# A change to a kernel

A Trainium2 kernel in Tile. Each change is traced through the code before it is run; then its result is given, and at the end why.

## The inputs

From the reference program:

~~~python
D_MODEL = 1024
BATCH = 1
SEQ = 1024
DEPTH = 2
N_MIXERS = 2
N_HEADS = 16
HEAD_DIM = D_MODEL // N_HEADS
CONV_WIDTH = 3
BRANCHES = ((128, 1), (512, 4), (2048, 16))
NUM_BUCKETS = 32
MAX_DISTANCE = 2048
D_FF = ((8 * D_MODEL // 3 + 255) // 256) * 256
EPS = 1e-6
NEG_INF = -1e30
kernel_name = "hybrid_shortconv_dilated_attn_swiglu"
_drawn_inputs = setup_inputs
def setup_inputs(seed: int = 0) -> dict:
    key = jax.random.key(seed)
    ks = jax.random.split(key, 14)
    n_conv = (DEPTH + 1) // 2
    n_attn = DEPTH // 2
    f32 = jnp.float32
    nrm = lambda k, shape, scale: jax.random.normal(k, shape, f32) * scale
    return {
        "x": nrm(ks[0], (BATCH, SEQ, D_MODEL), 1.0),
        "mix_norm": 1.0 + nrm(ks[1], (DEPTH, D_MODEL), 0.05),
        "ffn_norm": 1.0 + nrm(ks[2], (DEPTH, D_MODEL), 0.05),
        "final_norm": 1.0 + nrm(ks[3], (D_MODEL,), 0.05),
        "conv_w_in": nrm(ks[4], (n_conv, D_MODEL, 3 * D_MODEL), D_MODEL ** -0.5),
        "conv_kernel": nrm(ks[5], (n_conv, CONV_WIDTH, D_MODEL), CONV_WIDTH ** -0.5),
        "conv_w_out": nrm(ks[6], (n_conv, D_MODEL, D_MODEL), D_MODEL ** -0.5),
        "attn_w_qkv": nrm(ks[7], (n_attn, D_MODEL, 3 * D_MODEL), D_MODEL ** -0.5),
        "attn_w_out": nrm(ks[8], (n_attn, D_MODEL, D_MODEL), D_MODEL ** -0.5),
        "rel_bias": nrm(ks[9], (NUM_BUCKETS, N_HEADS), 0.2),
        "ffn_w_gate": nrm(ks[10], (DEPTH, D_MODEL, D_FF), D_MODEL ** -0.5),
        "ffn_w_up": nrm(ks[11], (DEPTH, D_MODEL, D_FF), D_MODEL ** -0.5),
        "ffn_w_down": nrm(ks[12], (DEPTH, D_FF, D_MODEL), D_FF ** -0.5),
    }
def setup_inputs(seed=0):
    import zlib
    import numpy as np
    out = dict(_drawn_inputs(seed))
    spreads = {}
    factors = {'rel_bias': 3.245}
    for name, (base, spread) in spreads.items():
        noise = np.random.default_rng([zlib.crc32(name.encode()), seed]).standard_normal(out[name].shape)
        drawn = base * np.exp(spread * noise) if base else spread * noise
        out[name] = __import__('jax').numpy.asarray(drawn.astype(out[name].dtype))
    for name, factor in factors.items():
        out[name] = (out[name] * factor).astype(out[name].dtype)
    return out
~~~

## The kernel

This version passes the check below. Parts that the changes do not touch are left out, as marked.

~~~python
import math
from itertools import chain
from contextlib import ExitStack
import numpy as np
import concourse.bass as bass
import concourse.tile as tile
from concourse import bass_isa, mybir
from concourse._compat import with_exitstack
F32 = mybir.dt.float32
F32R = mybir.dt.float32r
AF = mybir.ActivationFunctionType
ALU = mybir.AluOpType
PSUM = bass.MemoryType.PSUM
DRAM = bass.MemoryType.DRAM
S = 1024
# ... lines 16 to 18 left out
KT = D // 128
FT = DF // 128
HALF = 512
NPAIR = H // 2
EPS = 1e-6
NEG = -1e30
NBUCKET = 32
MAXDIST = 2048
WINOGRAD = (1, 2, 6, 5, 7, 3, 4)
DEEP, DEEPER = (2, 4), 10
def paired(pairs, chunk, tiles):
    order = [f for c in range(0, pairs, chunk) for a in range(2) for f in range(2 * c + a, 2 * (c + chunk), 2)]
    return order + list(range(2 * pairs, tiles))
# ... lines 32 to 38 stand in the diff
AO = 5
DEEP_ORDER = (1, 2, 5, 6, 7, 3, 4)
A1, E1 = 23, 31
A2, E2 = 95, 7
N1, N2 = A1 * E1, A2 * E2
L1 = 15 * A1 + 16
L2 = 3 * A2 + 64
G0 = N1
G3 = G0 + N2
NG = G3 + 64
def t5_bucket(dist):
    exact = NBUCKET // 2
    df = np.maximum(dist, 1).astype(np.float32)
# ... lines 52 to 72 left out
def trunk(ctx: ExitStack, tc: tile.TileContext, x, gains_in, cwi, ck, cwo, wqkv, wo, relb,
          wg, wu, wd, oneh, ident, out):
    nc = tc.nc
    consts = ctx.enter_context(tc.tile_pool(name="consts", bufs=1))
    pages = ctx.enter_context(tc.tile_pool(name="pages", bufs=1))
# ... lines 78 to 80 left out
    def page(name, dt=F32):
        return pages.tile([128, 1024], dt, name=name, tag="page", bufs=PAGES)
    scope = {}
    def half_page(name, dt=F32):
        return scope["pool"].tile([128, 512], dt, name=name, tag="half", bufs=scope["halves"])
    def bank():
        return psum.tile([128, 512], F32, name="bank", tag="bank")
    def half(h):
        return slice(h * HALF, (h + 1) * HALF)
# ... lines 90 to 92 left out
    ones = consts.tile([128, 128], F32)
# ... lines 94 to 97 left out
    def split(src, dst=None, eng=nc.vector):
        w = src.shape[1]
        if dst is None:
            if w <= HALF:
                t = page("w", F32R)
                dst = t[:, :w], t[:, HALF:HALF + w]
            else:
                dst = page("w_hi", F32R)[:, :w], page("w_lo", F32R)[:, :w]
        hi, lo = dst
        nc.scalar.activation(hi, src, AF.Copy)
        eng.tensor_tensor(out=lo, in0=src, in1=hi, op=ALU.subtract)
        return hi, lo
    raw_src, raw_tile, raw_state = [], {}, [0]
    ops, made, op_state = [], {}, [0, 0]
    combos, raw_base, sums_of = {}, {}, {}
    def load_raw(upto):
        while raw_state[0] < min(upto + 1, len(raw_src)):
            i = raw_state[0]
            raw_tile[i] = page("raw")
            nc.sync.dma_start(raw_tile[i][:, :raw_src[i].shape[1]], raw_src[i])
            raw_state[0] += 1
    def get_raw(i, ahead=2):
        load_raw(i + ahead)
        return raw_tile[i]
    def ensure(upto):
        while op_state[0] < min(upto + 1, len(ops)):
            key = ops[op_state[0] + 1][0] if op_state[0] + 1 < len(ops) else None
            if key in sums_of:
                sums_of.pop(key)()
            made[op_state[0]] = ops[op_state[0]][1]()
            op_state[0] += 1
    def take(key, ahead=1):
        i = op_state[1]
        assert ops[i][0] == key, (ops[i][0], key)
        ensure(i + ahead)
        op_state[1] += 1
        return made.pop(i)
    def add_slab(key, src):
        i = len(raw_src)
        raw_src.append(src)
        ops.append((key, lambda: split(get_raw(i)[:, :src.shape[1]])))
    def add_pair(u, rows, w, eng, upto, low=()):
        t = {}
        def combo(a, b, op):
            c = half_page("combo")[:, :w]
            eng.tensor_tensor(out=c, in0=a, in1=b, op=op)
            return c
        def raw(m, n, h):
            load_raw(upto(m))
            return raw_tile[rows[n]][:, h * w:h * w + w]
        def summed(m):
            if m not in t:
                if m == 7:
                    t[7] = combo(raw(7, 0, 0), raw(7, 1, 0), ALU.subtract)
                elif m == 3:
                    t[3] = combo(raw(3, 0, 1), t[6], ALU.subtract)
                else:
                    t[5] = combo(raw(6, 1, 0), raw(6, 1, 1), ALU.add)
                    t[6] = combo(t[5], raw(6, 0, 0), ALU.subtract)
            return t[m]
        def part(m):
            if m in (1, 2, 4):
                src = raw(m, *{1: (0, 0), 2: (0, 1), 4: (1, 1)}[m])
            else:
                src = summed(m) if m == 6 else (summed(m), t.pop(m))[0]
            return split(src, None, nc.vector)
        combos[u] = summed
        sums_of.update({("m", u, m): lambda m=m: summed(m) for m in (6, 7, 3)})
        return {m: (("m", u, m), lambda m=m: part(m)) for m in WINOGRAD}
    def add_deep(unit, key, u, rows, upto):
        sums, shared = {m: {} for m in DEEP}, {}
        def block(m, v, h):
            return raw_tile[rows[v][m // 4]][:, HALF + h * 256:HALF + h * 256 + 256]
        def sums_of(j, m):
            t, x = sums[m], lambda v, h: block(m, v, h)
            for i, a, b, op in ((5, (1, 0), (1, 1), ALU.add), (6, 5, (0, 0), ALU.subtract),
# ... lines 174 to 182 left out
        def part(i):
            load_raw(upto(i))
            w = page("w", F32R)
            return [split(source(m, i), (w[:, j * HALF:j * HALF + 256], w[:, j * HALF + 256:j * HALF + HALF]),
                          nc.vector)
                    for j, m in enumerate(DEEP)]
        def early(op):
            w = op()
            run(*[sums_of(j, m) for j, m in enumerate(DEEP)])
            return w
        name, op = unit[5]
        unit[5] = name, lambda: early(op)
        unit.update({DEEPER + i: (("deep", (key, u), i), lambda i=i: part(i)) for i in WINOGRAD})
# ... lines 196 to 206 stand in the diff
                deep = [(u + 1, DEEPER + i) for i in DEEP_ORDER]
                order += deep[:4] + [(u + 1, 3), deep[4]] + [(u + 2, 1)] * (u + 2 < nu) + deep[5:]
            return order
        for u in range(4, nu - 1):
            order += [(u, 6), (u, 5), (u, 7), (u + 1, 1), (u + 1, 2), (u, 4), (u, 3)]
        u = nu - 1
        return order + [(u, m) for m in (6, 5, 7, 4, 3)]
    def add_units(key, nu, column):
        units, slabs, base = [], {}, len(raw_src)
# ... lines 216 to 226 stand in the diff
                ahead = {m: 2 * u + 1 for m in WINOGRAD}
            else:
                ahead = {m: 2 * u + a for m, a in {1: 0 if u > 4 else 3, 6: 1, 5: 2, 7: 3, 3: 3}.items()}
            units.append(add_pair((key, u), [base + r for r in rows], HALF,
                                  nc.vector,
                                  lambda m, a=ahead: base + a[m],
                                  {0: (5, 4), 1: (2, 5, 4), 2: (1, 2)}.get(u, ()) if key == CONV else ()))
            if key != CONV and u > 4 and u % 2:
                add_deep(units[u], key, u, [[base + r - 2 * (1 - v) for r in rows] for v in range(2)],
                         lambda i, u=u: base + 2 * u + {1: 1, 2: 1, 3: 3, 4: 3}.get(i, 2))
        raw_src.extend(slabs[r] for r in range(2 * nu))
        ops.extend(units[u][m] for u, m in unit_order(nu, key == CONV))
    def add_down(key, w, pairs, chunk, last):
        for c in range(0, pairs, chunk):
            cols = slice(c * 256, (c + chunk) * 256)
            for n in range(0, KT, 4):
                r = len(raw_src)
                raw_src.extend(w[n + b][:, cols] for b in range(4))
                two = [add_pair((key, c, n + b), (r + b, r + b + 1), chunk * 128,
                                nc.vector,
                                lambda m, r=r: r + (3, 3, 6, 6, 4, 4, 5)[m - 1],
                                (1, 2, 6) if key == CONV and n == 0 else ()) for b in (0, 2)]
                ops.extend(t[m] for m in WINOGRAD for t in two)
        if key == CONV:
            for n in range(KT):
                add_slab(("co", 0, n), w[n][:, :CO * 128])
        for n in range(KT):
            add_slab(last + (n,), w[n][:, CO * 128 if key == CONV else pairs * 256:])
# ... lines 255 to 257 left out
    add_units(CONV, 3 * KT // 2, lambda u, n: cwi[(1, 2, 0)[u % 3] * KT + u // 3 * 2 + n])
    add_down(CONV, cwo, CONV_PAIRS, CONV_CHUNK, ("co", 1))
# ... lines 260 to 270 left out
    def product(w, ks, acts, banks):
        whi, wlo = w
        n = len(ks)
        for i, k in enumerate(ks):
            ahi, alo = acts[k]
            a = slice(i * 128, (i + 1) * 128)
            first, last = i == 0, i == n - 1
            for (c0, c1), b in banks.items():
                s = slice(c0, c1)
                b = b[:, :c1 - c0]
                nc.tensor.matmul(b, whi[:, a], ahi[:, s], start=first, stop=False)
# ... lines 282 to 284 left out
    def run(*gens):
        for _ in zip(*gens):
            pass
        for g in gens:
            for _ in g:
                pass
    HALVES = ((0, HALF), (HALF, S))
    def two_banks():
        return {c: bank() for c in HALVES}
# ... lines 294 to 297 left out
    X = [None] * KT
    class Norm:
        def __init__(self, gi):
            self.g = gi
            self.h = {}
            self.acc = self.rstd = None
# ... lines 304 to 310 left out
        def square(self, k, c0=0, c1=S, eng=nc.vector):
            s = slice(c0, c1)
            if self.acc is None:
                self.acc = page("acc")
                self.rstd = page("rstd")
            acc = self.acc
            if k == 0:
                nc.scalar.activation(acc[:, s], X[k][:, s], AF.Square)
                self.flush()
                return
            sq = page("sq")
            nc.scalar.activation(sq[:, s], X[k][:, s], AF.Square)
            self.flush()
            self.put_off = lambda: eng.tensor_tensor(out=acc[:, s], in0=acc[:, s], in1=sq[:, s], op=ALU.add)
        def add(self, k):
            hi, lo = page("h_hi", F32R), page("h_lo", F32R)
            nc.scalar.activation(hi, X[k], AF.Identity, scale=self.gain(k))
# ... lines 328 to 333 stand in the diff
                self.acc, self.rstd = page("acc"), page("rstd")
            acc = self.acc[:, s]
            if k == 1:
                self.odd = half_page("acc2")
            to = half_page("sq") if k > 1 else self.odd if k else acc
            nc.scalar.activation(to, X[k][:, s], AF.Square)
            if 1 < k < 6:
                nc.gpsimd.dma_start(out=(acc, self.odd)[k % 2], in_=to, accum_op=ALU.add)
            add = lambda t: nc.vector.tensor_tensor(out=acc, in0=acc, in1=t, op=ALU.add)
            if k == KT - 1:
                self.flush()
                add(self.odd)
                self.odd = None
            if k > 5:
                self.put_off = lambda: add(to)
        def stats(self, c0, c1):
# ... lines 350 to 352 left out
            b = bank()
            for t in range(nt):
                nc.tensor.matmul(b[:, t:t + 1], self.acc[:, c0 + 128 * t:c0 + 128 * t + 128], ones[:, 0:1],
# ... lines 356 to 368 left out
            for p0, n, diag in diags:
                b = bank()
                nc.tensor.matmul(b[:, :n], ones, diag[:, :n], start=True, stop=True)
                nc.scalar.activation(self.rstd[:, p0:p0 + n], b[:, :n], AF.Copy)
    def add_to_x(n, banks):
        for (c0, c1), b in banks.items():
            nc.vector.tensor_tensor(out=X[n][:, c0:c1], in0=X[n][:, c0:c1], in1=b[:, :c1 - c0], op=ALU.add)
    tables = dram.tile([H, G3], F32, name="tables")
    def bias_tables():
# ... lines 378 to 385 left out
        t = [page("t0"), page("t1")]
        for oh, (c0, c1) in zip(ohs, cols):
            w, g = c1 - c0, int(c0 >= G0)
            b = bank()
# ... lines 390 to 400 left out
        nc.vector.tensor_tensor(out=b2, in0=m, in1=d, op=ALU.add)
        nc.gpsimd.dma_start(tables[:, 0:G0], t[0][:H, :G0])
        nc.gpsimd.dma_start(tables[:, G0:G3], t[1][:H, :N2])
    class Strassen:
        def __init__(self, key, norm, nu, pairs, chunk, tiles, source):
            self.key, self.norm, self.nu, self.order = key, norm, nu, unit_order(nu, key == CONV)
            self.pairs, self.chunk, self.tiles, self.source = pairs, chunk, tiles, source
            self.b = {m: [None] * 4 for m in range(1, 8)}
            self.parts = {(q, m): dram.tile([128, HALF], F32, name=f"part_{key}_{q}_{m}")
                          for q in range(pairs) for m in range(1, 8)}
            self.plain = {f: dram.tile([128, S], F32, name=f"plain_{key}_{f}") for f in range(2 * pairs, tiles)}
            self.st, self.quads, self.hid, self.deep = {}, {}, {}, {}
            self.banks = set()
            self.ahead = 2
            self.slow = ((0, chunk - 1),)
        def page(self, m, k):
            p = page("b", F32R)
            self.b[m][k] = p[:, :HALF], p[:, HALF:]
            return self.b[m][k]
        def hi(self, m, k, t, eng=nc.vector):
            hi, lo = self.page(m, k)
            nc.scalar.activation(hi, t, AF.Copy)
            return lambda: eng.tensor_tensor(out=lo, in0=t, in1=hi, op=ALU.subtract)
        def mm(self, u, m, b, start=False, ahead=None):
            hi, lo = take(("m", (self.key,) + u, m), ahead or self.ahead)
# ... lines 426 to 435 left out
        def add(self, t, b):
            nc.vector.tensor_tensor(out=t, in0=t, in1=b, op=ALU.add)
            return t
        def bank(self):
            b = bank()
            self.banks.add(b.tensor.name)
            return b
        def fresh(self, v, name):
            return half_page(name) if v.tensor.name in self.banks else v
        def first(self, u):
            d = self.st[u]
            if "q" in d:
                self.add(d["u1"], d.pop("q"))
            return d["u1"]
        def products(self, filled, hooks={}):
            for n, (u, m) in enumerate(self.order):
                d = self.st.setdefault(u, {})
                if m > DEEPER:
                    self.deeper(u, m - DEEPER)
                elif self.key != CONV and u > 3:
# ... lines 456 to 461 left out
        def whole(self, u, m, d):
            if m == 1:
                d["p"] = self.bank()
            elif m in (2, 5):
                d["q" if m == 2 else "r"] = self.bank()
            self.mm((u,), m, d["q" if m == 2 else "r" if m in (5, 3) else "p"], m in (1, 2, 5))
            if m in (1, 6, 7):
                d[{1: "u1", 6: "u2", 7: "u3"}[m]] = self.save(d["p"])
            if (u, m) == (0, 6):
                self.first(0)
            if m == 4:
                self.out(u, (1, 0), d.pop("p"))
            elif m == 3:
# ... lines 475 to 482 stand in the diff
            if m == 1:
                d["p"] = self.bank()
            elif m == 5:
                d["r"] = self.bank()
            b = d["r" if m in (5, 3) else "p"]
            self.mm((u,), m, b, m in (1, 5), 3 if u % 2 and m == 7 else None)
            if m in (1, 6, 7):
                d[{1: "u1", 6: "u2", 7: "u3"}[m]] = self.save(b)
            elif m == 3:
                self.out(u, (0, 1), self.add(d.pop("u2"), d.pop("r")))
            if m in (5, 7) and "u3" in d and "r" in d:
                t = half_page("c22")
                nc.vector.tensor_tensor(out=t, in0=d["u3"], in1=d["r"], op=ALU.add)
                self.out(u, (1, 1), t)
        def deeper(self, u, i):
            ws = take(("deep", (self.key, u), i), 3)
            n = len(self.deep[DEEP[0]][i])
            for m, (hi, lo), to in zip(DEEP, ws, ("u1", "u3")):
                d = self.st[u].setdefault(m, {})
                if i in (1, 2, 5):
                    d[{1: "p", 2: "q", 5: "r"}[i]] = bank()[:, :256]
# ... lines 504 to 510 left out
                t = self.st[u - 1 + (i in (5, 7, 4))][to]
                self.add(t[:, 256:] if i in (6, 5, 7, 3) else t[:, :256], b)
            if i == WINOGRAD[-1]:
                for c, to in (((0, 0), "u1"), ((1, 0), "u3")):
                    for v in (u - 1, u):
                        self.out(v, c, self.st[v][to])
                del self.st[u - 1], self.st[u]
        def deepen(self, m):
# ... lines 519 to 521 left out
            def whole(h, c):
                t = half_page("deep")
                for k in range(2):
                    pool(t[:, k * 256:k * 256 + 256], *quarter(2 * h + k, c), ALU.add)
                return t
            def parts(t, place):
                if place == "b":
                    to = [quarter(k, 1) for k in range(2)]
                else:
                    if place == "page":
                        w = page("t", F32R)
                        hi, lo = w[:, :HALF], w[:, HALF:]
                    else:
                        hi, lo = half_page("t", F32R), half_page("t", F32R)
                    to = [[x[:, k * 256:k * 256 + 256] for x in (hi, lo)] for k in range(2)]
                    split(t, (hi, lo))
                    return to
                for k in range(2):
                    split(t[:, k * 256:k * 256 + 256], to[k])
                return to
# ... lines 542 to 555 left out
            d[6] = parts(t2, "half" if m == 2 else "page")
            yield
            d[7] = parts(t3, "page")
            yield
            d[4] = parts(t4, "half" if m == 2 else "page")
            while self.now <= self.order.index((3, m)):
                yield
            d[5] = parts(t1, "b")
        def store(self, q, c, g):
            if q >= self.pairs:
                nc.gpsimd.dma_start(self.plain[2 * q + c[0]][:, half(c[1])], g)
# ... lines 567 to 581 left out
            make(6, t[7], b11, ALU.add)
# ... lines 583 to 587 left out
        def load_x(self, *ns):
            for n in ns:
                X[n] = page("x")
                nc.sync.dma_start(X[n], self.source[n])
        def feed(self, c):
            tiles = None
            for m in WINOGRAD + (None,):
# ... lines 595 to 608 left out
        def feed_last(self, fs=None):
            for f in fs or self.plain:
                t = page("hin")
# ... lines 612 to 614 left out
        def down(self, c, n, feed):
            p, r = {}, {}
            later = {2: (1,), 6: (3,), 5: (4,), 7: (6,), 3: (5,), 4: (7,)}
            def add(n, h, b):
                nc.vector.tensor_tensor(out=X[n][:, half(h)], in0=X[n][:, half(h)], in1=b, op=ALU.add)
            for m in WINOGRAD:
                for k in (n, n + 2):
                    if m == 1:
                        p[k] = bank()
                    if m == 5:
                        r[k] = bank()
                    b = bank() if m == 2 else r[k] if m in (3, 5) else p[k]
                    self.mm((c, k), m, b, m in (1, 2, 5), 4)
                    add(k + (m in (5, 7, 4)), int(m in (6, 5, 7, 3)), b)
                next(feed, None)
                if c == n == 0:
                    self.load_x(*later.get(m, ()))
# ... lines 632 to 636 left out
        def at(self, u, m):
            return self.base + self.order.index((u, m))
        def run(self, start, hooks={}):
            self.base = op_state[1]
            last = self.nu - 1
            def filled(n):
                start(n)
                if self.key != CONV:
                    self.now = n + 1
                    i = self.order.index((3, 4))
                    if n == i - 10:
                        prep.append(self.deepen(2))
                    if n == i - 1:
                        prep.append(self.deepen(4))
                    for p in prep:
                        next(p, None)
                if self.key == CONV:
                    self.below(n, last)
                else:
                    if self.order[n][0] == last and n >= self.at(last, DEEPER + 6) - self.base:
                        next(feed, None)
                    if self.order[n] == (last, DEEPER + 7):
                        self.load_x(0, 2)
                        ensure(self.at(last, DEEPER + 4) + 4)
                self.idle(n)
            prep = []
            if self.key == CONV:
# ... lines 664 to 669 left out
                self.down(c, 0, feed)
                feed = self.feed(c + self.chunk) if c + self.chunk < self.pairs else self.feed_last()
                self.down(c, 4, feed)
            run(feed)
    class Conv(Strassen):
        def __init__(self, norm):
            super().__init__(CONV, norm, 3 * KT // 2, CONV_PAIRS, CONV_CHUNK, KT, x)
            self.c, self.g, self.y, self.waiting = {}, {}, {}, []
            self.ready = False
            self.low = self.halved(range(CO))
        def operand(self, m, k, n, t):
            hi, lo = self.page(m, k)
            nc.scalar.activation(hi, t, AF.Identity, scale=self.norm.gain(n))
# ... lines 683 to 689 stand in the diff
            for k in range(4):
                self.operand(1, k, k, X[k][:, a])
            yield
            for k in range(4):
                self.operand(2, k, 4 + k, X[4 + k][:, a])
            yield
# ... lines 696 to 703 stand in the diff
                stt(t2[k], X[k][:, a], gain(k), t3[k], op0=ALU.mult, op1=ALU.add)
                nxt = self.hi(6, k, t2[k])
                if lo:
                    lo()
                lo = nxt
                if k == 1:
                    yield
            lo()
            yield
            los = [self.hi(7, k, t3[k]) for k in range(4)]
            for lo in los:
                lo()
            yield
            for k in range(4):
                eng = nc.vector
                eng.tensor_tensor(out=X[k][:, b], in0=X[k][:, b], in1=X[k][:, a], op=ALU.subtract)
# ... lines 720 to 738 left out
        def conv(self, t, j, h):
# ... lines 740 to 745 left out
            for i, w in ((1, 32), (0, 64)):
                for o, a in ((y[:, w:], g[:, :HALF - w]), (y[:, :w], p[:, 64 - w:])):
                    nc.vector.scalar_tensor_tensor(o, a, tap(i), o, op0=ALU.mult, op1=ALU.add)
            eng = nc.vector
            eng.tensor_tensor(out=y, in0=y, in1=self.norm.rstd[:, half(h)], op=ALU.mult)
            self.y[t, h] = y
            yield 4
        def work(self, u, c, v):
            q, part = divmod(u, 3)
            t, h = c
            if part == 0:
                self.c[c] = self.fresh(v, "c")
                nc.vector.tensor_tensor(out=self.c[c], in0=v, in1=self.norm.acc[:, half(h)], op=ALU.mult)
                yield 1
            elif part == 1:
# ... lines 761 to 763 left out
                if h == 0:
                    yield from self.conv(t, 2 * q + t, 0)
                if (t, 0) in self.g and (t, 1) in self.g:
                    yield from self.conv(t, 2 * q + t, 1)
            else:
# ... lines 769 to 771 left out
                for _ in self.store(q, c, y):
                    yield 0
        def step(self, upto):
            while self.waiting and (upto is None or upto > 0):
                cost = next(self.waiting[0], None)
                if cost is None:
                    self.waiting.pop(0)
                elif upto is not None:
# ... lines 780 to 785 left out
        def halved(self, fs):
            raw = {}
            for f in list(fs) + [None]:
                if f is not None:
                    raw[f] = page("hin")
# ... lines 791 to 795 left out
        def below(self, n, last):
            if self.order[n][0] == last and n >= self.at(last, 2) - self.base:
                ensure(self.base + n + 2)
                next(self.low, None)
            if self.order[n] == (last, 7):
                self.load_x(0, 1)
                ensure(self.at(last, 3) + 2)
        def first_tiles(self):
            run(self.low)
            upper = self.halved(range(CO, KT))
            for n in range(KT):
# ... lines 807 to 812 left out
                if n >= 3:
                    next(upper, None)
            run(upper)
            for f in range(CO):
                del self.plain[f]
        def out(self, u, c, v):
            self.waiting.append(self.work(u, c, v))
        def mix(self, group1):
            norm = self.norm
            prep = self.operands()
            stats = norm.stats(0, S)
            late = [(k, h) for h in range(2) for k in range(4, KT)]
            def start(n):
# ... lines 826 to 868 stand in the diff
                nc.scalar.activation(norm.acc, norm.rstd, AF.Square)
                self.ready = True
            self.base = op_state[1]
# ... lines 872 to 878 stand in the diff
        def __init__(self, i, norm):
            super().__init__(i, norm, FT, FFN_PAIRS, FFN_CHUNK, FT, spill)
            self.f, self.xg, self.xd, self.gate = {}, {}, {}, {}
        def scaled(self, n, h, t, x=None):
            rstd = self.norm.rstd[:, half(h)]
            if x is None:
                nc.vector.scalar_tensor_tensor(t, X[n][:, half(h)], self.norm.gain(n), rstd, op0=ALU.mult, op1=ALU.mult)
            else:
                nc.vector.tensor_tensor(out=t, in0=x, in1=rstd, op=ALU.mult)
            return t
        def first_half(self):
            lo = None
            for k in range(KT):
# ... lines 892 to 899 left out
        def gained(self, n):
            t = X[n][:, half(0)]
            scale = (self.norm.gain(n), less[:, self.norm.g, n:n + 1])[n < 4]
            nc.scalar.activation(t, X[n][:, half(1)], AF.Identity, scale=scale)
            self.xg[n] = t
            if n > 3:
                self.xd[n - 4] = self.xg[n - 4]
                nc.gpsimd.dma_start(out=self.xd[n - 4], in_=t, accum_op=ALU.add)
        def second_half(self):
            tt = lambda out, a, b, op: nc.vector.tensor_tensor(out=out, in0=a, in1=b, op=op)
            rstd = self.norm.rstd[:, half(1)]
            t3, h, f = self.xd, {k: self.xg[4 + k] for k in range(4)}, self.f
            t2 = {k: X[4 + k][:, half(1)] for k in range(4)}
            low7, low = [], None
            for k in range(4):
                tt(t3[k], t3[k], rstd, ALU.mult)
                low7.append(self.hi(7, k, t3[k]))
            for k in range(4):
                tt(t2[k], t3[k], f[k], ALU.add)
# ... lines 919 to 931 left out
            for k in range(4):
                tt(h[k], h[k], rstd, ALU.mult)
# ... lines 934 to 955 left out
        def feed_forward(self, stats, last_step, after, final=None):
            prep = []
            def start(n):
                if n == 0:
                    last_step()
                    for m in (6, 7):
                        combos[self.key, 1](m)
                    ensure(self.at(3, 1))
                elif n == 1:
                    next(stats)
                    ensure(self.at(0, 6))
                elif n == 2:
                    run(stats)
                    prep.append(self.second_half())
                    next(prep[0])
                    nc.scalar.activation(scratch, eps, AF.Silu)
                    ensure(self.at(1, 6))
                elif n == 4:
                    ensure(self.at(1, 7))
                elif n in (5, 7, 8, 9, 11):
                    next(prep[0], None)
# ... lines 977 to 984 left out
    def by_columns(key, ks, acts, pieces, each, between, wide=4, ahead=1, added=lambda i, n: None):
        w = {}
        for i, piece in enumerate(pieces):
            for n in range(KT):
                if i == n == 0:
                    w.update({m: take(key + (m,)) for m in range(wide)})
                    ensure(op_state[1] + ahead)
                    banks = {m: {piece: bank()} for m in range(wide)}
                    run(*[product(w[m], ks, acts, banks[m]) for m in banks])
                elif i or n >= wide:
                    if i == 0:
                        w[n] = take(key + (n,), min(ahead, KT - 1 - n) or 1)
                    banks = {n: {piece: bank()}}
# ... lines 998 to 1003 left out
    def into_ffn(i, norm):
# ... lines 1005 to 1007 left out
        def step(k):
            next(pre[0], None)
            sw.gained(k)
        def group1(key, ks, acts):
            def added(j, n):
                if j == 0 and n > 3:
                    if n + 2 < KT:
                        ensure(op_state[1] + 1)
                    ensure(first_op + n - 4)
                elif j and n < 2:
                    ensure(first_op + n + 4)
            def between(j, n):
                nc.scalar.dma_start(spill[n][:, half(j)], X[n][:, half(j)])
                if j == 0:
# ... lines 1022 to 1027 left out
                    elif n == KT - 1:
# ... lines 1029 to 1031 left out
                elif n == 0:
                    pre.append(norm.stats(0, HALF))
                    next(pre[0])
                    for m in (6, 7):
                        combos[i, 0](m)
# ... lines 1037 to 1047 left out
        return sw, group1, norm.stats(HALF, S), last_step
# ... lines 1049 to 1058 left out
    def blk(j):
        return (j // 4) * HALF + (j % 4) * 8
    def attention(norm):
# ... lines 1062 to 1070 left out
        def qkv(p, first=False):
            parts[p] = {}
            held = []
            def evacuate(part, h, b):
                rstd = norm.rstd[:, half(h)]
                t = parts[p][part, h] = half_page("kq")
                if part == 1:
                    nc.vector.tensor_tensor(out=by_time(t), in0=by_residue(b), in1=by_residue(rstd), op=ALU.mult)
                else:
                    nc.vector.scalar_tensor_tensor(t, b, 0.125, rstd, op0=ALU.mult, op1=ALU.mult)
            stats = None
            for part in (1, 0):
                w = take(("qkv", p, part), 2 - part)
                for h in range(2):
                    b = bank()
                    yield from product(w, range(KT), norm.h, {HALVES[h]: b})
                    held.append((part, h, b))
                    if first and (part, h) in ((0, 0), (0, 1)):
                        stats = stats or norm.stats(0, S)
                        next(stats, None)
                    if not first or (part, h) == (0, 1):
# ... lines 1092 to 1095 left out
            if first:
                yield from value_tiles(0, 0)
            n = p - 1
            if first or n < NPAIR - 2:
                yield from value_tiles(0 if first else n // 2 + 1, 1 if first else n % 2)
        def value_tiles(g, j):
            if j == 0:
                wv[:] = [take(("v", g, i), 1) for i in range(2)]
            v = page("v")
            for b4 in range(4):
                t = 4 * j + b4
                b = bank()[:, :256]
# ... lines 1108 to 1130 left out
        def split_kq(p):
            t = parts[p]
            KS[p] = page("ka", F32R), page("kb", F32R)
            KC[p] = page("kca", F32R), page("kcb", F32R)
# ... lines 1135 to 1155 left out
        def scores(p, a, st):
# ... lines 1157 to 1178 left out
            b = bank()
            for r4 in range(4):
                mm(b[:, 128 * r4:128 * r4 + 128], klass(4 + r4), HALF + r4 * 32, kd)
            nc.vector.tensor_tensor(out=view(lh, 0, [[128, 4], [32, 4], [1, 32]]),
                                    in0=view(b, 0, [[32, 4], [128, 4], [1, 32]]),
                                    in1=view(bias, L1 + L2 - 1, [[-A2, 4], [0, 4], [-1, 32]]), op=ALU.add)
            m = page("m")
            st["m"] = m
            nc.vector.tensor_tensor(out=m[:, HALF:], in0=lf[:, HALF:], in1=lh, op=ALU.max)
            yield
            for j in range(0, 8, 2):
                b = bank()
# ... lines 1191 to 1197 left out
                nc.vector.tensor_tensor(out=view(ld, blk(j), [[32, 16], [8, 2], [1, 8]]),
                                        in0=view(b, 0, [[8, 16], [256, 2], [1, 8]]),
                                        in1=view(bias, L1 - 1, [[-A1, 16], [0, 2], [-1, 8]]), op=ALU.add)
                n = 2 if j < 6 else 1
                step = blk(j + 2) - blk(j + 1) if n == 2 else 8
                nc.vector.tensor_tensor(out=view(lp, blk(j + 1), [[32, 16], [step, n], [1, 8]]),
                                        in0=view(b, 128, [[8, 16], [256, n], [1, 8]]),
                                        in1=view(bias, L1 - 1 - 8, [[-A1, 16], [0, n], [-1, 8]]), op=ALU.add)
                if j == 2:
                    nc.vector.tensor_tensor(out=m[:, :HALF], in0=lf[:, :HALF], in1=ld[:, :HALF], op=ALU.max)
# ... lines 1208 to 1210 left out
            nc.vector.tensor_tensor(out=m[:, HALF:], in0=m[:, HALF:], in1=ld[:, HALF:], op=ALU.max)
            nc.vector.tensor_tensor(out=m[:, HALF:], in0=m[:, HALF:], in1=lp[:, HALF:], op=ALU.max)
            mb = page("mb")
            st["mb"] = mb
            nc.gpsimd.partition_all_reduce(mb, m, 128, bass_isa.ReduceOp.max)
            yield
        def softmax(st):
            lf, lh, ld, lp, mb = (st[n] for n in ("lf", "lh", "ld", "lp", "mb"))
            for dst, m in ((lf, mb), (lh, mb[:, HALF:]), (ld, mb),
                           (view(lp, 8, [[32, 16], [1, 24]]), view(mb, 8, [[32, 16], [1, 24]])),
                           (lp[:, HALF:], mb[:, HALF:])):
# ... lines 1222 to 1224 left out
        def values(p, a, st):
            lf, lh, ld, lp = (st[n] for n in ("lf", "lh", "ld", "lp"))
            acc = [bank(), bank()]
            kd = [[128, 4], [1, 32]]
            b1 = [[32, 16], [1, 8]]
            def mm(ih, off, dims, u, rhs, first=False, last=False):
                nc.tensor.matmul(view(acc[ih], off, dims), vx[:, u, 64 * a:64 * a + 128], rhs,
                                 start=first, stop=last)
            for ih in range(2):
                for r4 in range(4):
                    mm(ih, r4 * 32, kd, 8 + r4, view(lf, ih * HALF + r4 * 32, kd), first=r4 == 0)
# ... lines 1236 to 1247 left out
            o, z = st["o"], st["z"]
            n0 = slice(64 * a, 64 * a + 64)
            z0 = slice(64 - 64 * a, 128 - 64 * a)
            for ih in range(2):
                s = slice(ih * HALF, (ih + 1) * HALF)
                nc.scalar.activation(z[n0, s], acc[ih][z0], AF.Copy)
                nc.scalar.activation(o[n0, s], acc[ih][n0], AF.Copy)
            yield
        def finish(p):
# ... lines 1257 to 1272 left out
            wide = lambda t: bass.AP(t.tensor, t.offset, [[HALF, 2], [1, HALF]])
            thin = lambda t: bass.AP(t.tensor, t.offset, [[8, 128], [1, 8]])
            nc.gpsimd.dma_start(wide(zd), z[0:65:64, HALF:])
            zc = scope["pool"].tile([128, 8], F32, name="zl", tag="zl", bufs=1)
            nc.gpsimd.dma_start(zc, thin(zd))
            acts[p] = page("o_hi", F32R), page("o_lo", F32R)
# ... lines 1279 to 1281 left out
            def parts(h):
                split(o[:, half(h)], [t[:, half(h)] for t in acts[p]])
# ... lines 1284 to 1289 left out
            def rest():
                scaled(HALF, S)
# ... lines 1292 to 1296 left out
            nc.gpsimd.dma_start(z[:, HALF:], bass.AP(rd.tensor, rd.offset, [[HALF, 2], [0, 64], [1, HALF]]))
# ... lines 1298 to 1305 left out
        def slot(n, dense, ndense, late=0, hook=iter(())):
            def other(k):
                for _ in range(k):
                    next(dense, None)
# ... lines 1310 to 1317 left out
            if n:
                q, b = divmod(n - 1, 2)
                if b == 0:
                    OZ[q] = page("o"), page("z")
# ... lines 1322 to 1328 left out
            if a == 0 and n and not late:
                other(1)
                used += 1
            for i in range(8):
                next(sc, None)
                next(pv, None)
                next(pv, None)
                if i >= late and i % 2 == 0:
# ... lines 1337 to 1347 left out
            for i in range(8):
                if a == 1 and i == 2:
                    attended()
                if a == 1 or i < FIN0 or i > SOFT:
                    next(extra, None)
# ... lines 1353 to 1358 left out
                if i >= SOFT:
                    next(hook, None)
                other(left * (i + 1) // 8 - left * i // 8)
            run(extra)
        def load_attended(ps):
            raw = {p: page("oin") for p in ps}
# ... lines 1365 to 1369 left out
        def out_product(g, ps, acts):
            for n in range(KT):
                w = take(("ao", g, n))
                X[n] = page("x")
                nc.sync.dma_start(X[n], spill[n])
                for c in HALVES:
                    b = bank()
# ... lines 1377 to 1383 left out
        for i, _ in enumerate(qkv(0, first=True)):
            if i == 4 * (KT + 1) - 1:
                later = split_kq(0)
            next(later, None)
        run(later)
        live = {}
        ahead_ao = [k for k, f in ops].index(("ao", 1, AO_WIDE - 1))
        for p in range(NPAIR):
# ... lines 1392 to 1394 left out
            elif not last:
                done = load_attended(range(AO))
                first = {}
                def halves():
                    for q, t in done.items():
                        first[q] = split(t)
                        yield
                dense = chain(qkv(p + 1), out_product(0, range(AO), first))
# ... lines 1403 to 1409 left out
        ensure(ahead_ao)
# ... lines 1411 to 1414 left out
    def load_first():
        for n in range(KT):
            X[n] = page("x")
        for i in range(5):
            raw_tile[i] = page("raw")
        raw_state[0] = 5
        half_of = lambda t, src, h: nc.sync.dma_start(t[:, half(h)], src[:, half(h)])
        raw = lambda i, h: half_of(raw_tile[i], raw_src[i], h)
        raw(0, 0)
        for n in range(4):
            half_of(X[n], x[n], 0)
        raw(2, 0)
        raw(0, 1)
        for n in range(4, KT):
            half_of(X[n], x[n], 0)
        raw(2, 1)
        raw(3, 0)
        raw(3, 1)
# ... lines 1433 to 1444 stand in the diff
    with tc.tile_pool(name="first", bufs=1) as scope["pool"]:
        scope["halves"] = 20
        conv = Conv(Norm(0))
        sw, group1, *rest = into_ffn(0, Norm(2))
        conv.mix(group1)
        norm = Norm(1)
        tab = bias_tables()
        def after(n):
            norm.add(n)
            if n in (0, 2):
                next(tab, None)
        sw.feed_forward(*rest, after)
    with tc.tile_pool(name="second", bufs=1) as scope["pool"]:
        scope["halves"] = 8
        acts = attention(norm)
    with tc.tile_pool(name="third", bufs=1) as scope["pool"]:
# ... lines 1461 to 1463 left out
        norm = Norm(4)
        def final(key, ks, hid):
            pieces = ((0, HALF), (HALF, 768), (768, S))
            sums, scale = [], []
            def each(n, c):
                s = slice(*c)
                if norm.acc is None:
                    norm.acc, norm.rstd = page("acc"), page("rstd")
                if n == 0:
                    nc.scalar.activation(norm.acc[:, s], X[n][:, s], AF.Square)
                else:
                    sq = page("sq")
                    nc.scalar.activation(sq[:, s], X[n][:, s], AF.Square)
                    sums.append((sq, s))
                nc.scalar.activation(X[n][:, s], X[n][:, s], AF.Identity, scale=norm.gain(n))
            def add_squares(keep=0):
                while len(sums) > keep:
                    sq, s = sums.pop(0)
                    nc.vector.tensor_tensor(out=norm.acc[:, s], in0=norm.acc[:, s], in1=sq[:, s], op=ALU.add)
            def scaled(i, n, rstd):
                s = slice(*pieces[i])
                nc.vector.tensor_tensor(out=X[n][:, s], in0=X[n][:, s], in1=rstd, op=ALU.mult)
                (nc.sync, nc.scalar)[n % 2].dma_start(out[n][:, s], X[n][:, s])
            def some(k):
                for _ in range(min(k, len(scale))):
                    scaled(*scale.pop(0))
            def squared_sum(i, extra=None):
                c0, c1 = pieces[i]
                nt = (c1 - c0) // 128
                b = bank()
                for t in range(nt):
                    cols = slice(c0 + 128 * t, c0 + 128 * t + 128)
                    nc.tensor.matmul(b[:, t:t + 1], norm.acc[:, cols], ones[:, 0:1], start=True, stop=extra is None)
                    if extra is not None:
                        nc.tensor.matmul(b[:, t:t + 1], extra[:, cols], ones[:, 0:1], start=False, stop=True)
# ... lines 1499 to 1506 left out
            def spread(diag):
                b = bank()
                w = diag.shape[1]
                nc.tensor.matmul(b[:, :w], ones, diag, start=True, stop=True)
                return b[:, :w]
            diags = []
            def between(i, n):
# ... lines 1514 to 1518 left out
                elif i and n == 3:
                    s = slice(*pieces[i - 1])
                    nc.scalar.activation(norm.rstd[:, s], spread(diags.pop()), AF.Copy)
                    scale.extend((i - 1, k, norm.rstd[:, s]) for k in range(KT))
# ... lines 1523 to 1531 left out
            rstd = spread(diag)
            for n in range(KT):
                scaled(last, n, rstd)
        sw.feed_forward(*rest, None, final)
def layouts(i):
# ... lines 1537 to 1539 left out
    def rows(w, pairs, chunk):
# ... lines 1541 to 1547 left out
    return dict(
# ... lines 1549 to 1551 left out
        conv_w_out=rows(i["conv_w_out"][0], CONV_PAIRS, CONV_CHUNK),
# ... lines 1553 to 1557 left out
        ffn_w_down=np.stack([rows(w, FFN_PAIRS, FFN_CHUNK) for w in i["ffn_w_down"]]),
# ... lines 1559 to 1576 left out
~~~

## The check

Each version is built for the chip and then run in the instruction-level simulator with its race detector on. The run must end, and the outputs must be finite and agree with the reference within bounds. A version can fail by a data race, a semaphore race, a deadlock, NaN or inf, wrong values, a read of memory that it has not written, or a refusal by the build. The simulator fills memory that was never written with NaN and refuses most reads of bytes that still belong to an earlier tile. Tile gives a tile its slot at its first write; tiles of one tag take their slots in the order in which the code first writes them, while other ready work may be reordered; a deadlock over slots is found when the kernel is built. The race detector takes semaphore waits and drains, with what follows from them, as order. Queue order serves between TensorE's matmuls and transposes, except in the row-tile case below; on another engine it does not order a compute instruction's write after an earlier compute instruction's read, whatever the distance. It also counts as data races, when nothing orders them, two engines on one PSUM bank and 32-partition quadrant, reads included; two matmuls from different row tiles of one tiling mode into one bank and quadrant; and two Pool instructions in which different Q7 cores both read or both write the same 16 partitions, the cores being counted from each operand's start partition. A wait on an engine's compute instruction covers its earlier compute instructions. Most reads of SBUF or PSUM bytes last written under another tensor's name are refused, padding included.

## Change 1, to the kernel above

~~~diff
--- before.py
+++ after.py
@@ -32,7 +32,7 @@
 FFN_PAIRS, FFN_CHUNK = 9, 3
 CONV_PAIRS, CONV_CHUNK, CO = 0, 1, 4
 CONV = "conv"
-PAGES = 41
+PAGES = 36
 SOFT = 4
 FIN0 = 2
 AO_WIDE = 5
@@ -196,11 +196,11 @@
     def unit_order(nu, conv):
         order = [(0, 1), (1, 1), (0, 2), (1, 2), (2, 1), (2, 2), (3, 1)]
         if conv:
-            order += [(0, 6), (1, 6), (3, 2)] + [(u, m) for m in (7, 5, 4, 3) for u in (0, 1)]
+            order += [(3, 2), (4, 1), (4, 2)] + [(u, m) for m in (6, 7, 5, 4, 3) for u in (0, 1)]
             order += [(2, 6), (2, 5), (2, 7)]
         else:
             order += [(3, 2)] + [(u, m) for m in (6, 7, 4, 5, 3) for u in (0, 1)] + [(2, 6), (2, 5), (2, 7)]
-        order += [(3, 6), (2, 4), (2, 3), (3, 5), (3, 7), (4, 1)] + [(4, 2)] * conv + [(3, 4), (3, 3)]
+        order += [(3, 6), (2, 4), (2, 3), (3, 5), (3, 7)] + [(4, 1)] * (not conv) + [(3, 4), (3, 3)]
         if not conv:
             for u in range(4, nu, 2):
                 order += [(u, 6), (u, 5), (u, 7), (u + 1, 1), (u, 3), (u + 1, 6), (u + 1, 5), (u + 1, 7)]
@@ -216,11 +216,16 @@
         raw_base[key] = base
         for u in range(nu):
             rows = ((0, 1), (2, 5), (3, 6), (4, 7))[u] if u < 4 else (2 * u, 2 * u + 1)
+            if key == CONV and u < 5:
+                rows = ((0, 1), (2, 6), (3, 7), (4, 8), (5, 9))[u]
             for n in range(2):
                 slabs[rows[n]] = column(u, n)
             if u < 4 or key == CONV:
                 a = ((2, 5), (3, 7), (4, 7), (4, 9))[u] if u < 4 else (2 * u + 3, 2 * u + 3)
                 ahead = {m: a[m > 2] for m in WINOGRAD}
+                if key == CONV and u < 5:
+                    a = ((2, 6), (3, 8), (4, 9), (5, 9), (5, 11))[u]
+                    ahead = {m: a[m > 2] for m in WINOGRAD}
                 if key != CONV and u < 2:
                     ahead = ({1: 2, 2: 3, 6: 4, 7: 5, 4: 5, 5: 5, 3: 5}, {1: 3, 2: 4, 6: 5, 7: 5, 4: 6, 5: 6, 3: 7})[u]
             elif u % 2:
@@ -328,6 +333,21 @@
             nc.vector.scalar_tensor_tensor(lo, X[k], self.gain(k), hi, op0=ALU.mult, op1=ALU.subtract)
             self.h[k] = (hi, lo)
             self.square(k)
+        def summed(self, k, h):
+            s = half(h)
+            if self.acc is None:
+                self.acc, self.rstd, self.odd, self.sq = page("acc"), page("rstd"), page("acc2"), None
+            to = (self.acc, self.odd)[k % 2][:, s]
+            if k < 2:
+                nc.scalar.activation(to, X[k][:, s], AF.Square)
+                return
+            self.sq = page("sq") if k % 2 == 0 else self.sq
+            sq = self.sq[:, half(k % 2)]
+            nc.scalar.activation(sq, X[k][:, s], AF.Square)
+            nc.gpsimd.dma_start(out=to, in_=sq, accum_op=ALU.add)
+        def joined(self):
+            nc.vector.tensor_tensor(out=self.acc, in0=self.acc, in1=self.odd, op=ALU.add)
+            self.odd = self.sq = None
         def chained(self, k, c0, c1):
             s = slice(c0, c1)
             if self.acc is None:
@@ -475,8 +495,8 @@
                 self.out(u, (0, 1), self.add(d.pop("u2"), d.pop("r")))
             elif m in (5, 7) and "u3" in d and "r" in d:
                 self.out(u, (1, 1), self.add(d.pop("u3"), d["r"]))
-            if m == 2 and u > 3 or (u, m) == (0, 4):
-                for x in (u,) if u else range(4):
+            if m == 2 and u > 4 or (u, m) in ((0, 4), (3, 7)):
+                for x in {0: range(4), 3: (4,) * (self.key == CONV)}.get(u, (u,)):
                     self.out(x, (0, 0), self.first(x))
                     del self.st[x]["u1"]
         def shallow(self, u, m, d):
@@ -683,7 +703,7 @@
             nc.vector.scalar_tensor_tensor(lo, t, self.norm.gain(n), hi, op0=ALU.mult, op1=ALU.subtract)
         def squares(self, ns, h):
             for n in ns:
-                self.norm.square(n, h * HALF, h * HALF + HALF, eng=nc.vector)
+                self.norm.summed(n, h)
         def operands(self):
             gain, stt = self.norm.gain, nc.vector.scalar_tensor_tensor
             a, b = half(0), half(1)
@@ -696,8 +716,6 @@
             t3, t2 = [half_page("t3") for k in range(4)], [half_page("t2") for k in range(4)]
             for k in range(4):
                 nc.scalar.activation(t3[k], X[k][:, b], AF.Identity, scale=gain(k))
-            for m in (6, 7, 3):
-                combos[CONV, 0](m)
             lo = None
             for k in range(4):
                 stt(t3[k], X[4 + k][:, b], gain(4 + k), t3[k], op0=ALU.mult, op1=ALU.subtract)
@@ -826,43 +844,48 @@
                 if n == 0:
                     next(prep)
                     ensure(self.at(2, 2))
+                    self.squares(range(4), 0)
                 elif n == 1:
                     next(prep)
                 elif n == 2:
-                    ensure(self.at(3, 1))
+                    self.first(0)
                     next(prep)
                 elif n == 3:
+                    self.first(1)
+                    ensure(self.at(3, 2))
+                    combos[CONV, 0](6)
+                    ensure(self.at(4, 2))
+                elif n == 4:
                     ensure(self.at(0, 6))
                     combos[CONV, 1](6)
-                    combos[CONV, 1](7)
-                    next(prep)
                     ensure(self.at(1, 6))
                     self.squares(range(4), 1)
-                elif n == 4:
-                    ensure(self.at(0, 7))
+                elif n == 5:
+                    next(prep)
                     next(prep)
                 elif n == 7:
                     ensure(self.at(1, 7))
+                    self.first(2)
+                elif n == 8:
                     next(prep)
                     ensure(self.at(1, 5))
-                elif n == 8:
+                elif n == 9:
+                    self.first(3)
+                    self.first(4)
                     next(prep)
                     ensure(self.at(1, 4))
                 elif n == 11:
-                    self.first(1)
                     next(prep, None)
                     ensure(self.at(1, 3))
                 elif n == 18:
                     self.ahead = 3
-                for _ in range({7: 1, 9: 2, 11: 2, 12: 3}.get(n, 0)):
+                if n > 9 and late:
                     k, h = late.pop(0)
                     self.squares((k,), h)
                     if h:
                         X[k] = None
             def gather():
-                for u in range(1, 4):
-                    if "q" in self.st[u]:
-                        self.first(u)
+                norm.joined()
                 next(stats)
             def spread():
                 run(stats)
@@ -872,7 +895,6 @@
             ensure(self.at(0, 1))
             next(prep)
             ensure(self.at(0, 2))
-            self.squares(range(4), 0)
             self.run(start, {(2, 6): gather, (2, 7): spread})
             group1("co", self.plain, self.hid)
     class Swiglu(Strassen):
@@ -1433,12 +1455,15 @@
         for k in range(4):
             half_of(X[k], x[k], 1)
             half_of(X[4 + k], x[4 + k], 1)
-        nc.sync.dma_start(raw_tile[4], raw_src[4])
-        nc.sync.dma_start(raw_tile[1], raw_src[1])
+        for i in (4, 1):
+            nc.sync.dma_start(raw_tile[i], raw_src[i])
+    nc.vector.memset(ones, 1.0)
     load_first()
     nc.gpsimd.dma_start(taps, ck)
     nc.gpsimd.dma_start(eye, ident)
-    nc.vector.memset(ones, 1.0)
+    warm = bank()
+    for _ in range(10):
+        nc.tensor.matmul(warm[:, :128], ones, ones, start=True, stop=True)
     nc.vector.memset(eps, EPS)
     nc.vector.memset(zcol, 0.0)
     last_part = []
~~~

### Trace

1. The hunks in order.
 - `PAGES` goes from 41 to 36. It is the slot count of tag "page", which X, raw, w, b, acc, rstd, sq and hin all share.
 - `unit_order` for conv moves (3,2), (4,1), (4,2) ahead of the 6/7/5/4/3 blocks of units 0 and 1.
 - Conv slab rows and raw lookahead are renumbered for u < 5.
 - `Norm.summed` and `joined` are new: pages acc, rstd, acc2, a shared sq, and an accumulating gpsimd DMA.
 - `whole` changes when unit 4 emits block (0,0).
 - `squares` calls `summed`, and one forced-combos loop goes.
 - The `start` hooks and the `late` rate change, `gather` calls `joined`, and the squares before `run` move to n == 0.
 - The `ones` memset moves earlier, and ten warm matmuls write a new bank.

2. Slab rows: are all filled? u = 0..4 gives (0,1), (2,6), (3,7), (4,8), (5,9), which is 0..9 once each; u = 5 gives (10,11). Lookahead for m of 1 or 2 is 2, 3, 4, 5, 5 against first rows 0, 2, 3, 4, 5. For later m it is 6, 8, 9, 9, 11 against second rows 1, 6, 7, 8, 9. Every raw tile is loaded before use, and `load_first` still fills 0..4.

3. Conv order: indices 0..6 are (0,1), (1,1), (0,2), (1,2), (2,1), (2,2), (3,1). Then 7:(3,2), 8:(4,1), 9:(4,2), 10:(0,6), 11:(1,6), 12:(0,7), 13:(1,7), 14:(0,5), 15:(1,5), 16:(0,4), 17:(1,4), 18:(0,3), 19:(1,3), 20:(2,6). The tail drops (4,1) and (4,2) for conv, so nothing repeats. `(u, m) in ((0, 4), (3, 7))` emits units 0..3 and then unit 4, and `m == 2 and u > 4` covers the rest. Each unit emits (0,0) once.

4. `summed`: are its operands legal and written? For k of 0 and 1 a Square writes acc and acc2 for that half; later k write half k % 2 of sq and accumulate by DMA. `late` lists all of h = 0 before h = 1, and range(4) starts each half with k = 0, 1. For k = 5 the page made at k = 4 is reused, as intended. The Trainium skill's DMA page permits accumulation only on the gpsimd path, which this uses, and warns that accumulates on the same bytes must be ordered by a wait. Tile tracks these as accesses to one tile and emits the semaphores. `joined` reads both halves of both tiles, all written by n = 17, before the hook at (2,6).

5. Warm matmuls: `ones` is memset before them, 128x128 fp32 into 128 columns of one bank, each with start=True. They are all TensorE in one tile position, and nobody reads the result. This holds.

6. Slots: which pages must be held together in conv? Tile first-writes tiles of a tag in code order, so a page stays pinned if its last reader needs a page first written later. A w tile awaiting only its matmul can drain and is not counted.
 The operands come from `self.page(m, k)`, `p = page("b", F32R)`, seven m by four k: 28 pages. All are read by every later unit, so none is released early.

7. When are they all written? `next(prep)` runs once before `run`, then at n = 0, 1, 2, twice at 5, then 8, 9, and last at 11 as `next(prep, None)`. No further `next(prep)` is printed, and (0,3) at n = 18 needs b[3]. So the last b page is first written by n = 11, in a branch above that trip's `late` pop. The lines making the later operands are left out; the count of 28 rests on `self.b`, the use of all seven m, and this page method.

8. What else is pinned at that last b page?
 - X[4..7]: `late` begins at n = 10 with (4,0), (5,0), (6,0), (7,0), and reaches (4,1) at n = 14 and (6,1) at n = 16. `page("sq") if k % 2 == 0` first writes a page there, after the b page. So all four X pages are pinned: 4.
 - acc and acc2: written from n = 0 and read until `joined` at (2,6): 2. rstd is not yet written and is not counted.
 - Raw: `ensure(self.at(1, 6))` at n = 4 loads up to a[1] of unit 1, which is 8, so raws 0..8 exist. Raws 7 and 8 are second rows of units 2 and 3; (2,4) and (3,4) split them into w pages written later, so both are pinned. Raw 5 is unit 4's first row; its sums for 6 and 3 need raw 9, a page not yet written, so it is pinned: 3.
 The total is 28 + 4 + 2 + 3 = 37, against 36 slots. Raws 3 and 4 are not counted, since their remaining readers write half pages only, though those reads come later in the code.

9. Can anything counted leave first? Freeing X[4..7] needs sq pages behind the waiting b page. Freeing acc2 needs the late squares. Freeing raws 5, 7 and 8 needs w or raw pages behind it. The b pages are read by all later units, whose w pages are also behind it. So the last b page waits on pages that themselves wait on it. Old `PAGES = 41` leaves room for 37.

10. A second place, the FFN deep phase. It has 28 b pages, plus "page" parts for d[7] of m = 2 and for d[6], d[7], d[4] of m = 4, which makes 32. At deep 3 of odd u, `{1: 1, 2: 1, 3: 3, 4: 3}` has loaded raws 2u+2 and 2u+3. Raws 2u and 2u+1 still wait for deep 4, whose w is written later. That is 36 held, and deep 3's own w page is the 37th. Lines of `deepen` and of the deep sources are left out, yet the printed ones give the same excess.

11. Weighing: rows, order, accumulation and warm matmuls close. The smaller page count does not: two independent counts exceed 36 by one, each with a cycle over slots that reordering cannot break. A slot deadlock is found at the build, before any value is computed. The uncertainty is in the left-out operand lines, where some b page might be shared. The forecast is a deadlock over "page" slots, first in the conv operand phase.

Verdict before the run: it deadlocks (chance of passing: 10 in 100).

### Result

The version deadlocked.

~~~text
DeadlockException: Deadlock detected!
Tile w_507 (needed by I-508, InstActivation from kernel.py::107) is waiting for a slot of tag 'page' of pool 'pages' (bufs=36); all of that tag's slots are held by acc2_304, acc_302, b_248, b_251, b_254, b_257, b_281, b_284, b_287, b_290, b_341, b_345, b_364, b_369, b_458, b_460, b_462, b_464, raw_123, raw_124, raw_125, raw_126, raw_127, raw_387, raw_395, raw_422, raw_424, w_504, x_115, x_116, x_117, x_118, x_119, x_120, x_121, x_122.
If the tiles on a line above must be live at the same time, raise bufs= for their tag or give some of them another tag.
  line 1595, in kernel: with tile.TileContext(nc) as tc:
~~~

## Trying a fix

All 36 slots are held: acc and acc2, 16 b pages (m = 1, 2, 6, 7), raws 0 to 8, eight X and w_504, so w_507 gets none. Both w tiles likely come from `ensure(self.at(1, 7))` at n = 7: (0,7) waits for the save of (0,6), coded later. `PAGES = 36` sets it off, but 41 alone likely falls short. At n = 9 there would be 24 b, nine raws, four X, two sums and four early w: 43. At n = 11 the last b pages precede the squares that free X[4..7]. A repair restores the 41 slots that the FFN deep phase needs too, leaves those w to `take`, frees raws 0 and 2 by early sums, and writes the last operands at n = 17. `first(4)` moves from n = 9 to n = 11.

~~~diff
--- before.py
+++ after.py
@@ -33,5 +33,5 @@
 CONV_PAIRS, CONV_CHUNK, CO = 0, 1, 4
 CONV = "conv"
-PAGES = 36
+PAGES = 41
 SOFT = 4
 FIN0 = 2
@@ -865,17 +865,16 @@
                     next(prep)
                 elif n == 7:
-                    ensure(self.at(1, 7))
+                    for u, m in ((0, 3), (1, 7), (1, 3)):
+                        combos[CONV, u](m)
                     self.first(2)
                 elif n == 8:
                     next(prep)
-                    ensure(self.at(1, 5))
                 elif n == 9:
                     self.first(3)
+                    next(prep)
+                elif n == 11:
                     self.first(4)
-                    next(prep)
-                    ensure(self.at(1, 4))
-                elif n == 11:
+                elif n == 17:
                     next(prep, None)
-                    ensure(self.at(1, 3))
                 elif n == 18:
                     self.ahead = 3
@@ -883,6 +882,6 @@
                     k, h = late.pop(0)
                     self.squares((k,), h)
-                    if h:
-                        X[k] = None
+                    if not late:
+                        X[4:] = [None] * (KT - 4)
             def gather():
                 norm.joined()
~~~

After the n = 9 operands the held pages are two sums, 24 b, seven raws and four X: 37. One sq and one w make 39 of 41. At n = 17 raws 1, 6, 0 and 2 are gone, and three of the X[4..7] squares are complete, so the last four b pages fit. The early sums hold a few more half pages, which seem to fit in 20. The left-out operand lines and PSUM bank pressure near (2,5) remain the main risk, so a pass is somewhat more likely than not. Chance of passing: 60 in 100.

The patched version passed the check.

The run confirms that 41 slots with the new hooks pass the check; the patched version was not run on a chip. It cures the fault by adding capacity and lowering demand, and gives up the cut to 36 and the early (0,7) to (1,3) splits. "the 41 slots that the FFN deep phase needs too" is unproven: the trace counts 37 there. Later counts and `first(4)` rest on left-out lines; no hunk ran alone, 41 included.

## Why change 1 failed

The rule that decides the case is the check's: a tile gets its slot at its first write, tiles of one tag in code order, so the build stops when a tile finds every slot of its tag held and none can be released without work that comes behind that tile's first write. A tile that finds the slots held only for a while just waits.

Before the change, `PAGES = 41` protected these lines, and so did the old schedule. The loop over (6, 7, 3) read raw 0 for its last sum early. The squares of X[4..7] began at n == 7, and one accumulator page served where two do now. The order with (0,6) at place 7 also brought its save ahead of the w page of (1,7), made at n == 7.

On a chip. The build stops while the instructions are being ordered, so no program exists and nothing reaches a chip.

The trace in hindsight. The forecast was right, and a deadlock over "page" slots in the conv phase is what the message reports. Its place was wrong: the stall comes earlier than the place counted. Step 9 decided it, yet "the last b page waits" is not what was met first: the waiter is `w_507`, with 16 b pages held, not 28. Step 6's "can drain and is not counted" does not hold here: `w_504` is among the holders. Step 8's 28 + 4 + 2 + 3 = 37 is not the reported set, and step 7 rests on left-out operand lines, as the trace admits. Step 10's FFN count of 37 also rests on left-out lines, and the result does not settle it; the patched version has 41 slots there.

To carry over. When a change lowers `bufs` of a shared tag and also loads earlier or moves operand steps, count the live tiles at each new first write in code order, including a finished slab still waiting for its matmul, not only at the final peak.
